# A change to a kernel

A Trainium2 kernel in raw Bass. Each change is traced through the code before it is run; then its result is given, and at the end why.

## The inputs

From the reference program:

~~~python
D_MODEL = 1024
BATCH = 1
SEQ = 2048
DEPTH = 1
HEAD_DIM = 64
N_HEADS_A = 8
N_HEADS_B = 8
WIDTH_A = N_HEADS_A * HEAD_DIM
WIDTH_B = N_HEADS_B * HEAD_DIM
MIX_WIDTH = WIDTH_A + WIDTH_B
IN_SIZES = (WIDTH_A, WIDTH_A, WIDTH_A, WIDTH_B, WIDTH_B, WIDTH_B, MIX_WIDTH)
IN_COLS = sum(IN_SIZES)
DILATED_CONFIGS = ((128, 1), (512, 4), (2048, 16))
BLK = 128
N_BUCKETS = 32
MAX_DISTANCE = 2048
LN_EPS = 1e-5
DEEPNORM_ALPHA = (2.0 * DEPTH) ** 0.25
DEEPNORM_BETA = (8.0 * DEPTH) ** -0.25
kernel_name = "hybrid_dilated_stickbreaking_deepnorm"
_drawn_inputs = setup_inputs
def setup_inputs(seed: int = 0) -> dict:
    key = jax.random.key(seed)
    ks = jax.random.split(key, 10)
    x = jax.random.normal(ks[0], (BATCH, SEQ, D_MODEL), jnp.float32)
    ln0_g = 1.0 + 0.02 * jax.random.normal(ks[1], (D_MODEL,), jnp.float32)
    ln0_b = 0.02 * jax.random.normal(ks[2], (D_MODEL,), jnp.float32)
    col_scale = np.ones((IN_COLS,), np.float32)
    offs = np.concatenate([[0], np.cumsum(IN_SIZES)])
    col_scale[offs[2]:offs[3]] = DEEPNORM_BETA
    col_scale[offs[5]:offs[6]] = DEEPNORM_BETA
    w_in = (jax.random.normal(ks[3], (DEPTH, D_MODEL, IN_COLS), jnp.float32)
            * (D_MODEL ** -0.5) * jnp.asarray(col_scale))
    w_out = (jax.random.normal(ks[4], (DEPTH, MIX_WIDTH, D_MODEL), jnp.float32)
             * (MIX_WIDTH ** -0.5) * DEEPNORM_BETA)
    b_out = 0.02 * jax.random.normal(ks[5], (DEPTH, D_MODEL), jnp.float32)
    ln_g = 1.0 + 0.02 * jax.random.normal(ks[6], (DEPTH, D_MODEL), jnp.float32)
    ln_b = 0.02 * jax.random.normal(ks[7], (DEPTH, D_MODEL), jnp.float32)
    rel_bias = 0.5 * jax.random.normal(ks[8], (N_BUCKETS, N_HEADS_A), jnp.float32)
    return {"x": x, "ln0_g": ln0_g, "ln0_b": ln0_b, "w_in": w_in, "w_out": w_out,
            "b_out": b_out, "ln_g": ln_g, "ln_b": ln_b, "rel_bias": rel_bias}
def setup_inputs(seed=0):
    import zlib
    import numpy as np
    out = dict(_drawn_inputs(seed))
    spreads = {}
    factors = {'ln0_b': 2.73, 'b_out': 3.228, 'ln_g': 2.74, 'ln_b': 2.868, 'rel_bias': 8.0}
    for name, (base, spread) in spreads.items():
        noise = np.random.default_rng([zlib.crc32(name.encode()), seed]).standard_normal(out[name].shape)
        drawn = base * np.exp(spread * noise) if base else spread * noise
        out[name] = __import__('jax').numpy.asarray(drawn.astype(out[name].dtype))
    for name, factor in factors.items():
        out[name] = (out[name] * factor).astype(out[name].dtype)
    return out
~~~

## The kernel

This version passes the check below. Parts that the changes do not touch are left out, as marked.

~~~python
from contextlib import ExitStack
import numpy as np
import concourse.bass as bass
from concourse import mybir
F32 = mybir.dt.float32
F32R = mybir.dt.float32r
ALU = mybir.AluOpType
ACT = mybir.ActivationFunctionType
T = 2048
D = 1024
DH = 64
HEADS = 8
WIDTH = HEADS * DH
IN_COLS = 6 * WIDTH + 2 * WIDTH
GATE_COL = 6 * WIDTH
P = 128
KD = D // P
TB = T // P
CH = 512
NCH = T // CH
QB = CH // P
DILATIONS = (1, 4, 16)
# ... lines 23 to 25 left out
TOE = 3 * P
# ... lines 27 to 31 left out
def at(it, per_turn, n):
    return it * per_turn + n
# ... lines 34 to 67 left out
class Memory:
    def __init__(self, nc, stack):
        self.nc, self.stack = nc, stack
        self.semaphores = []
    def sb(self, name, shape, dtype=F32):
        return self.stack.enter_context(self.nc.sbuf_tensor(name, shape, dtype))
    def ps(self, name, shape=(P, CH)):
        return self.stack.enter_context(self.nc.psum_tensor(name, list(shape), F32))
    def ring(self, name, n, shape, dtype=F32):
        return [self.sb(f"{name}{i}", shape, dtype) for i in range(n)]
    def banks(self, name, n):
        return [self.ps(f"{name}{i}") for i in range(n)]
    def sems(self, name, n):
        return [self.sem(f"{name}{i}") for i in range(n)]
    def sem(self, name):
        self.semaphores.append(self.stack.enter_context(self.nc.semaphore(name)))
        return self.semaphores[-1]
SEGMENTS = (("qk", 3 * WIDTH, 2 * WIDTH, 8), ("vb", 5 * WIDTH, 0, 4), ("va", 2 * WIDTH, 0, 4),
            ("gate", GATE_COL + WIDTH, WIDTH, 4), ("qk", 0, 0, 8), ("gate", GATE_COL, 0, 4))
TILES = [(kind, row + P * j, j) for kind, _, row, tiles in SEGMENTS for j in range(tiles)]
W_TILES = 20
A_TILES = len(TILES) - W_TILES
def front_phase(nc, x, w_tiles, ln_g, ln_b, rel_bias, onehot, toe_d, qk_hi_d, qk_lo_d, gate_d, va_d, dv_d,
                vend_d, wa_d, h_d, ident, mv, rstd, h_hi, h_lo):
    LEAD = 3
    STEPS = NCH * KD
    X_SLOTS, W_SLOTS, ST_SLOTS, ACC_SLOTS, T_SLOTS, V_SLOTS = 8, 3, 2, 4, 2, 2
# ... lines 95 to 112 left out
    with ExitStack() as stack:
# ... lines 114 to 132 left out
        x_loaded = m.sems("x_loaded", X_SLOTS)
# ... lines 134 to 142 left out
        w_first_loaded = m.sems("w_first_loaded", LEAD)
        wa_loaded, wa_stored = m.sems("wa_raw_loaded", A_SLOTS), m.sems("wa_stored", A_SLOTS)
# ... lines 145 to 152 left out
        st_stored = m.sems("st_stored", ST_SLOTS)
# ... lines 154 to 163 left out
        def _(sp):
# ... lines 165 to 169 left out
            def load_w(t):
                if t >= LEAD:
                    sp.wait_ge(w_split, t)
                done = w_first_loaded[t] if t < LEAD else w_loaded
                sp.dma_start(raw_of(t), w_tiles[t]).then_inc(done, 16)
# ... lines 175 to 188 left out
            def store(n):
# ... lines 190 to 193 left out
                done = st_stored[n % ST_SLOTS]
                hi, lo = st[n % ST_SLOTS][:, 0:CH], st[n % ST_SLOTS][:, CH:2 * CH]
                if kind == "qk":
                    sp.dma_start(qk_hi_d[row:row + P, cols], hi).then_inc(done, 16)
                    sp.dma_start(qk_lo_d[row:row + P, cols], lo).then_inc(done, 16)
                elif kind == "gate":
                    sp.dma_start(gate_d[row:row + P, cols], lo).then_inc(done, 16)
                elif kind == "vb":
                    sp.dma_start(dv_d[cols, 2 * j:2 * j + 2, :].rearrange("(b p) h x -> p b (h x)", p=P),
                                 st[n % ST_SLOTS][:].rearrange("p (b y) -> p b y", b=QB)).then_inc(done, 16)
                else:
                    src = st[n % ST_SLOTS][:].rearrange("p (b h x) -> p b h x", b=QB, h=2)
                    for hh in range(2):
                        sp.dma_start(va_d[2 * j + hh, cols, :, :].rearrange("(b p) a d -> p b (a d)", p=P),
                                     src[:, :, hh, :]).then_inc(done, 16)
# ... lines 209 to 254 left out
            for slot in range(ST_SLOTS):
                sp.wait_ge(st_stored[slot], stored_by(len(GROUPS) - ST_SLOTS + slot))
            sp.wait_ge(vend_stored, 16 * 2)
            sp.wait_ge(h_stored, 16 * 4)
            for slot in range(A_SLOTS):
                sp.wait_ge(wa_stored[slot], 32 * A_TILES // A_SLOTS)
        @block.gpsimd
        def _(pool):
# ... lines 263 to 293 left out
        def _(pe):
# ... lines 295 to 366 left out
        def _(act):
# ... lines 368 to 370 left out
            def high_w(t):
# ... lines 372 to 375 left out
                if t >= W_SLOTS:
                    act.wait_ge(proj_done, max(n for n, (u, _) in enumerate(GROUPS) if u == t - W_SLOTS) + 1)
                act.activation(w_hi[w_slot(t)][:], raw_of(t), ACT.Copy).then_inc(w_hi_done, 1)
            def normed(s):
                g, k = divmod(s, KD)
                act.wait_ge(tp_done, s + 1)
                act.activation(tp[s % T_SLOTS][:], tp[s % T_SLOTS][:], ACT.Identity,
                               scale=g_col[:, k:k + 1], bias=b_col[:, k:k + 1]).then_inc(full_done, 1)
                act.wait_ge(full_done, s + 1)
                act.activation(h_hi[g][:, k, :], tp[s % T_SLOTS][:], ACT.Copy).then_inc(hi_done, 1)
            def first(n):
# ... lines 387 to 389 left out
                if kind in ("vb", "va"):
                    v = V_INDEX[n]
                    act.wait_ge(vtp_done, v + 1)
                    dst = st[n % ST_SLOTS][:].bitcast(F32R).rearrange("p (q x) -> p q x", x=2 * DH)
                    src = vtp[v % V_SLOTS][:].rearrange("p (q d) -> p q d", d=DH)
                    act.activation(dst[:, :, 0:DH], src, ACT.Copy).then_inc(first_done, 1)
# ... lines 396 to 424 left out
            for n in range(MAIN, len(GROUPS)):
# ... lines 426 to 443 left out
                if n == VB_LAST + 2:
                    act.wait_ge(vend_tp, 1)
                    act.activation(vend_t[:], tp[0][0:2 * TB, :], ACT.Copy).then_inc(vend_copied, 1)
        @block.vector
        def _(dve):
# ... lines 449 to 469 left out
            def second(n):
                kind = KIND[n]
                dve.wait_ge(first_done, n + 1)
                if kind in ("vb", "va"):
                    v = V_INDEX[n]
                    dst = st[n % ST_SLOTS][:].rearrange("p (q x) -> p q x", x=2 * DH)
                    src = vtp[v % V_SLOTS][:].rearrange("p (q d) -> p q d", d=DH)
# ... lines 477 to 479 left out
                hi, lo = st[n % ST_SLOTS][:, 0:CH], st[n % ST_SLOTS][:, CH:2 * CH]
# ... lines 481 to 485 left out
            def out_of_acc(n):
# ... lines 487 to 491 left out
                if KIND[n] == "va":
# ... lines 493 to 546 left out
                    dve.tensor_tensor(wa_slot(a, 0).bitcast(F32R), wa_slot(a, 0), wa_slot(a, 1),
                                      ALU.subtract).then_inc(wa_split, 1)
        return m.semaphores
class HeadTiles:
    QK_LOADS = 5
    FIRST_LOADS = 2 * QK_LOADS
    def __init__(self, nc, stack, h_hi, h_lo):
# ... lines 554 to 569 stand in the diff
                                     (self.q_hi2, 0, qk_hi_d, q), (self.q_hi2, DH, qk_hi_d, q),
                                     (self.q_lo0, 0, qk_lo_d, q)):
            sp.dma_start(tile[par][half:half + DH, cols].bitcast(F32), src[bass.ds(row, DH), cols]) \
                .then_inc(loaded, 16)
    def load_bias(self, sp, toe_d, head, par):
        for c in range(3):
            flat = toe_d[c, bass.ds(head, 1), :, :].rearrange("o a b -> o (a b)")
            band = flat[:, P - 1:P - 1 + P * (TOE - 1)].rearrange("o (i u) -> (o i) u", u=TOE - 1)
            sp.dma_start(self.bias[par][:, c, :], band[:, 0:2 * P]).then_inc(self.bias_loaded[par], 16)
def stick_phase(nc, spent, heads, a_stored, y_stored, h_hi, h_lo, wa_d, h_d, qk_hi_d, qk_lo_d, gate_d, dv_d, vend_d,
                toe_d, selector, mask, ident, y_d):
    QB_STEPS = NCH * (NCH + 1) // 2 * QB
    UNITS = [(h, g, c) for h in range(HEADS) for g in range(NCH) for c in range(g, -1, -1)]
    STEPS = len(UNITS) * QB
# ... lines 584 to 586 left out
    W_SLOTS, W_IN, Z_SLOTS, T_SLOTS, PART_SLOTS, Q_SLOTS = 12, 4, 2, 2, 4, 3
# ... lines 588 to 590 left out
    FIRST = KD * 3
    H_PIECES = 4
    def keys(n):
# ... lines 594 to 598 left out
    def deal():
        vector = [0.11 + 0.00225 * keys(n) + (0.06 + 0.001 * (CH - P * first_block(n))) for n in range(STEPS)]
        tensor = [0.00091 * keys(n) + 0.00132 * (CH - P * first_block(n)) for n in range(STEPS)]
        low, high = 0.5, 4.0
        for _ in range(50):
# ... lines 604 to 608 left out
        done, out = 0.227 * FIRST, []
        for v, t in zip(vector, tensor):
            done += max(high * v - t, 0.0)
            out.append(min(A_STEPS, int(done / 0.227 + 0.5)))
# ... lines 613 to 617 left out
    def a_group(a):
        kind, row, _ = TILES[W_TILES + a % A_TILES]
# ... lines 620 to 623 left out
    with ExitStack() as stack:
        m = Memory(nc, stack)
        wa_hi = m.ring("wa_hi", 2, [P, KD, P], F32R)
        wa_lo = m.ring("wa_lo", 2, [P, KD, P], F32R)
        st = m.ring("st_a", 2, [P, 2 * CH])
        k_both = m.ring("kb_both", 2, [P, T], F32R)
        q_hi2 = m.ring("qb_hi2", Q_SLOTS, [P, CH], F32R)
        q_lo0 = m.ring("qb_lo0", Q_SLOTS, [P, CH], F32R)
        dv = m.ring("dv", 2, [P, TB, 2 * DH], F32R)
        v_end = m.ring("v_end", 2, [QB, NCH, 2 * DH], F32R)
# ... lines 634 to 645 left out
        k_loaded = [m.sems(f"kb{par}_loaded", NCH) for par in range(2)]
        dv_loaded = [m.sems(f"dv{par}_loaded", NCH) for par in range(2)]
        q_loaded, gate_loaded = m.sems("qb_loaded", Q_SLOTS), m.sems("b_gate_loaded", 2)
        v_end_loaded = m.sems("v_end_loaded", 2)
        sel_loaded, mask_loaded, sel_done = m.sem("sel_loaded"), m.sem("mask_loaded"), m.sem("sel_done")
        zeros_set, q_zeros_set = m.sem("b_zeros_set"), m.sem("b_q_zeros_set")
        wa_loaded, h_loaded = m.sems("wa_loaded", 2), m.sems("h_loaded", 2)
        a_done, a_first, a_second = m.sem("a_done"), m.sem("a_first"), m.sem("a_second")
# ... lines 654 to 659 left out
        def _(sp):
# ... lines 661 to 669 left out
            def load_q(n):
# ... lines 671 to 674 left out
                for dst, src in ((q_hi2[n % Q_SLOTS][0:DH, :], qk_hi_d), (q_hi2[n % Q_SLOTS][DH:P, :], qk_hi_d),
                                 (q_lo0[n % Q_SLOTS][0:DH, :], qk_lo_d)):
                    sp.dma_start(dst.bitcast(F32), src[row:row + DH, cols]).then_inc(q_loaded[n % Q_SLOTS], 16)
# ... lines 678 to 689 left out
            def load_gate(n):
                if n >= 2:
                    sp.wait_ge(y_done, n - 1)
                h, g = divmod(n, NCH)
                sp.dma_start(gate[n % 2][:], gate_d[WIDTH + h * DH:WIDTH + (h + 1) * DH, g * CH:(g + 1) * CH]) \
                    .then_inc(gate_loaded[n % 2], 16)
# ... lines 696 to 711 left out
            def store_a(a):
# ... lines 713 to 715 left out
                hi, lo = st[a % 2][:, 0:CH], st[a % 2][:, CH:2 * CH]
                if kind == "qk":
                    sp.dma_start(qk_hi_d[row:row + P, cols], hi).then_inc(a_stored[a % 2], 16)
                    sp.dma_start(qk_lo_d[row:row + P, cols], lo).then_inc(a_stored[a % 2], 16)
                else:
                    sp.dma_start(gate_d[row:row + P, cols], lo).then_inc(a_stored[a % 2], 16)
            def load_first(upto):
                cols = slice(0, T - CH) if upto < NCH else slice(T - CH, T)
                stored = A_TILES * (upto - 1) + 4
                sp.wait_ge(a_done, A_TILES * (NCH - 1))
                sp.wait_ge(a_stored[stored % 2], a_stored_by(stored))
                heads.load_qk(sp, qk_hi_d, qk_lo_d, 0, 0, heads.first_loaded, cols)
            def load_first_bias():
                heads.load_bias(sp, toe_d, 0, 0)
            later = {}
            def plan(s, what, *args):
                later.setdefault(s, []).append((what, args))
# ... lines 733 to 747 left out
            for n in range(GROUPS):
# ... lines 749 to 751 left out
                if n + 2 < GROUPS:
                    plan(LAST[n] + VALUES_LAG + 4, load_gate, n + 2)
# ... lines 754 to 773 left out
            load_gate(0)
            load_gate(1)
            for s in range(STEPS + VALUES_LAG + 8):
                for what, args in later.get(s, ()):
                    what(*args)
        @block.gpsimd
        def _(pool):
            for semaphore in spent:
                pool.sem_clear(semaphore)
            for slot in range(Q_SLOTS):
                pool.memset(q_lo0[slot][DH:P, :].bitcast(F32), 0.0).then_inc(q_zeros_set, 1)
# ... lines 785 to 791 stand in the diff
        @block.tensor
        def _(pe):
            def scores(n):
                (h, g, c), i = UNITS[n // QB], n % QB
                group = h * NCH + g
                if c == g and i == 0:
                    pe.wait_ge(k_loaded[h % 2][g], 32 * (h // 2 + 1))
# ... lines 799 to 801 left out
                width = keys(n)
                q, k = slice(i * P, (i + 1) * P), slice(c * CH, c * CH + width)
                z = z_ps[n % Z_SLOTS][:, 0:width]
                pe.matmul(z, q_hi2[group % Q_SLOTS][:, q], k_both[h % 2][:, k], start=True, stop=False)
                pe.matmul(z, q_lo0[group % Q_SLOTS][:, q], k_both[h % 2][:, k], start=False, stop=True) \
# ... lines 807 to 817 left out
            def values(n):
# ... lines 819 to 830 left out
                cols = slice(first_block(n) * P, CH)
                pe.wait_ge(lo_done, n + 1)
                pe.matmul(o[:, cols], dv[h % 2][:, c * QB + j, :], WT_hi[n % PART_SLOTS][:, cols],
                          start=False, stop=False)
                pe.matmul(o[:, cols], dv[h % 2][:, c * QB + j, :], WT_lo[n % PART_SLOTS][:, cols],
# ... lines 836 to 864 left out
        def _(act):
# ... lines 866 to 872 left out
            def high_part(n):
                cols = slice(first_block(n) * P, CH)
                act.wait_ge(t_done, n + 1)
                if n >= PART_SLOTS:
                    act.wait_ge(av_done, n - PART_SLOTS + 1)
# ... lines 878 to 884 left out
            def first(a):
                act.wait_ge(a_done, a + 1)
                if a >= 2:
                    act.wait_ge(a_stored[a % 2], a_stored_by(a - 2))
# ... lines 889 to 904 left out
        def _(dve):
# ... lines 906 to 920 left out
            def low_part(n):
                cols = slice(first_block(n) * P, CH)
                dve.wait_ge(hi_done, n + 1)
                if n >= PART_SLOTS:
                    dve.wait_ge(av_done, n - PART_SLOTS + 1)
                dve.tensor_tensor(WT_lo[n % PART_SLOTS][:, cols], t_ps[n % T_SLOTS][:, cols],
                                  WT_hi[n % PART_SLOTS][:, cols].bitcast(F32), ALU.subtract).then_inc(lo_done, 1)
# ... lines 928 to 933 left out
            def second(a):
                dve.wait_ge(a_first, a + 1)
                hi, lo = st[a % 2][:, 0:CH], st[a % 2][:, CH:2 * CH]
                if a_group(a)[0] == "qk":
                    dve.tensor_tensor(lo.bitcast(F32R), acc[a % 2][:], hi, ALU.subtract).then_inc(a_second, 1)
                else:
                    dve.tensor_tensor(lo, acc[a % 2][:], hi, ALU.mult).then_inc(a_second, 1)
            dve.memset(zeros[:], 0.0).then_inc(zeros_set, 1)
            dve.wait_ge(zeros_set, 1)
# ... lines 943 to 945 left out
            for s in range(STEPS + VALUES_LAG + 2):
# ... lines 947 to 953 left out
                if s - VALUES_LAG - 1 in LAST:
                    add_halves(LAST.index(s - VALUES_LAG - 1))
    return [a_stored_by(A_GROUPS - 2 + slot) for slot in range(2)], [16 * GROUPS // 2] * 2
def dilated_phase(nc, heads, a_stored, all_stored, b_stored, all_y_stored, qk_hi_d, qk_lo_d, gate_d, va_d, toe_d, ident, y_d):
    TURN_HEADS = 2
    PAIRS = HEADS // TURN_HEADS
    NTILE = TB
    ORDER = (2, 1, 0)
    def tiles_of(c):
        per = TB // DILATIONS[c]
        return [(r * per + n, r, n) for r in range(DILATIONS[c]) for n in range(per)]
    def make_bunches():
        out = []
        for c in ORDER:
            tiles, size = tiles_of(c), (4 if c == 2 else 2)
            for a in range(0, NTILE, size):
                col, bunch = 0, []
                for idx, r, n in tiles[a:a + size]:
                    nk = 1 if n == 0 else 2
                    bunch.append((c, idx, r, n, nk, col))
                    col += nk * P
                out.append((bunch, col))
        return out
    BUNCHES = make_bunches()
    NB = len(BUNCHES)
    STEPS = TURN_HEADS * NB
    OBANKS = 3 * NTILE // 4
    def bank_of(c, idx):
        return ORDER.index(c) * (NTILE // 4) + idx // 4
    LAG_T, LAG_H, LAG_L, LAG_V, LAG_O = 2, 2, 2, 4, 5
# ... lines 984 to 998 stand in the diff
        o_low = m.ring("oa_low", 2, [P, 4, DH])
        rows = m.ring("rows", 2, [P, 3, NTILE, ROW])
        moved = m.sb("moved", [P, 2, NTILE, ROW])
        neg_m = m.sb("neg_m", [P, NTILE])
        diff = m.sb("diff", [P, 3, NTILE])
        weight = m.sb("weight", [P, 3, NTILE])
        den = m.sb("den", [P, 3, NTILE])
        factor = m.sb("factor", [P, 3, NTILE])
        y_pos = m.sb("y_pos", [P, TB, P])
        term = m.sb("term", [P, TB, DH])
        gate = m.sb("gate_a", [P, T])
        s_ps, t_ps = m.banks("s_ps", 2), m.banks("pt_ps", 2)
# ... lines 1011 to 1017 stand in the diff
        pv_done, low_copied, rows_done = m.sem("pv_done"), m.sem("oa_low_copied"), m.sem("rows_done")
        second_moved, first_moved, rows_back = m.sem("second_moved"), m.sem("first_moved"), m.sem("rows_back")
        sp_passed = m.sem("a_sp_passed")
        passed = m.sem("a_passed")
        small, diff_done, weigh_done = m.sem("small_step"), m.sem("diff_done"), m.sem("weigh_done")
        exp_small = m.sem("exp_small")
        pool_step, merged = m.sem("pool_step"), m.sem("merged")
# ... lines 1025 to 1027 left out
        V_LOADS = (2, 4, 2)
        SMALL = 6
        block = stack.enter_context(nc.Block())
        def run_turns(eng, one_step):
            for s in range(STEPS):
                one_step(0, None, s)
            with eng.Fori(1, PAIRS) as it:
                for s in range(STEPS):
                    one_step(it, it - 1, s)
            for s in range(STEPS, STEPS + max(LAG_O, LAST_WEIGH + 2)):
# ... lines 1038 to 1057 stand in the diff
                    sp.dma_start(y_d[bass.ds(pair * P, P), ch * CH:(ch + 1) * CH],
                                 gate[:, ch * CH:(ch + 1) * CH]).then_inc(y_stored, 16)
# ... lines 1060 to 1068 stand in the diff
                sp.sem_inc(sp_passed, 1)
# ... lines 1070 to 1101 stand in the diff
            pe.sem_inc(pt_done, SCORE_SLOTS)
            pe.sem_inc(pv_done, PART_SLOTS)
            pe.sem_inc(y_done, NCH)
            def scores(it, b):
                par, bunch = b // NB, BUNCHES[b % NB][0]
# ... lines 1107 to 1131 stand in the diff
                last.then_inc(pt_done, 1)
            def values(it, b):
                par, bunch = b // NB, BUNCHES[b % NB][0]
                pe.wait_ge(lo_done, 2 + at(it, STEPS, b + 1))
# ... lines 1136 to 1148 stand in the diff
            def transpose_pair(pair, last_pair=False):
                pe.wait_ge(merged, 1 + at(pair, 2, 1 if last_pair else 2))
                for ch in range(NCH):
                    if last_pair:
                        pe.wait_ge(last_merged, ch + 1)
                    pe.wait_ge(gated, at(pair, NCH, ch + 1))
                    for j in range(4):
# ... lines 1156 to 1161 left out
                if then := behind(it, before, s, STEPS, LAG_T):
                    transpose_weights(*then)
                if then := behind(it, before, s, STEPS, LAG_V):
                    values(*then)
                if s == PAIR_AT and before is not None:
                    transpose_pair(before)
            run_turns(pe, one_step)
# ... lines 1169 to 1182 stand in the diff
            def high_part(it, b):
                width = BUNCHES[b % NB][1]
                act.wait_ge(pt_done, SCORE_SLOTS + at(it, STEPS, b + 1))
                act.wait_ge(pv_done, at(it, STEPS, b + 1))
                act.activation(PT_hi[b % PART_SLOTS][:, 0:width], t_ps[b % 2][:, 0:width], ACT.Copy).then_inc(hi_done, 1)
            def copy_low(it, par, bank, b):
                n = par * OBANKS + bank
                act.wait_ge(pv_done, PART_SLOTS + at(it, STEPS, b + 1))
                act.wait_ge(rows_done, at(it, 2 * OBANKS, n + 1))
                src = o_ps[n % 2][:].rearrange("p (i a d) -> p i a d", i=4, a=2)
                act.activation(o_low[n % 2][:], src[:, :, 1, :], ACT.Copy).then_inc(low_copied, 1)
# ... lines 1194 to 1196 left out
            def one_step(it, before, s):
                if then := behind(it, before, s, STEPS, LAG_O):
                    turn, b = then
                    for bank in BANKS_AFTER[b % NB]:
                        copy_low(turn, b // NB, bank, b)
# ... lines 1202 to 1205 left out
                if s == WEIGH_AT + NB:
# ... lines 1207 to 1213 left out
        def _(dve):
            dve.sem_inc(min_done, 2)
            dve.sem_inc(lo_done, 2)
            dve.sem_inc(rows_done, 2)
            dve.sem_inc(gated, 2)
            def minima(it, b):
                par, bunch = b // NB, BUNCHES[b % NB][0]
                if b % NB == 0:
                    dve.wait_ge(bias_loaded[par], at(it, 48, 48))
                    if not (isinstance(it, int) and it == 0):
                        dve.wait_ge(merged, 1 + at(it, 2, par - 1))
                dve.wait_ge(s_done, at(it, STEPS, b + 1))
                dve.wait_ge(exp_done, at(it, STEPS, b + 1))
# ... lines 1227 to 1233 stand in the diff
            def low_part(it, b):
                width = BUNCHES[b % NB][1]
                dve.wait_ge(hi_done, at(it, STEPS, b + 1))
                dve.wait_ge(pv_done, at(it, STEPS, b + 1))
                dve.tensor_tensor(PT_lo[b % PART_SLOTS][:, 0:width], t_ps[b % 2][:, 0:width],
                                  PT_hi[b % PART_SLOTS][:, 0:width].bitcast(F32), ALU.subtract).then_inc(lo_done, 1)
            def add_halves(it, par, bank, b):
                n = par * OBANKS + bank
                dve.wait_ge(low_copied, 2 + at(it, 2 * OBANKS, n + 1))
                src = o_ps[n % 2][:].rearrange("p (i a d) -> p i a d", i=4, a=2)
                c, quad = ORDER[bank // 4], bank % 4
                dve.tensor_tensor(rows[par][:, c, 4 * quad:4 * quad + 4, 0:DH], src[:, :, 0, :],
                                  o_low[n % 2][:], ALU.add).then_inc(rows_done, 1)
# ... lines 1247 to 1259 left out
            def weigh_sums(it, par):
# ... lines 1261 to 1268 left out
                dve.tensor_tensor(factor[:], weight[:], den[:, 0, :].unsqueeze(1).broadcast_to([P, 3, NTILE]),
# ... lines 1270 to 1276 left out
            def merge_last(ch):
                tiles = slice(4 * ch, 4 * ch + 4)
                out, part = y_pos[:, tiles, DH:P], term[:, tiles, :]
                if ch == 0:
                    dve.wait_ge(merged, 2 * PAIRS)
                    dve.wait_ge(weigh_done, 2 * PAIRS)
                for c in range(3):
                    src = rows[1][:, 0, tiles, 0:DH] if c == 0 else moved[:, c - 1, tiles, 0:DH]
                    share = factor[:, c, tiles].unsqueeze(2).broadcast_to([P, 4, DH])
                    dve.tensor_tensor(out if c == 0 else part, src, share, ALU.mult).then_inc(last_step, 1)
# ... lines 1287 to 1294 left out
            def one_step(it, before, s):
                if s < STEPS:
                    minima(it, s)
                if then := behind(it, before, s, STEPS, LAG_O):
                    turn, b = then
                    for bank in BANKS_AFTER[b % NB]:
                        add_halves(turn, b // NB, bank, b)
                if then := behind(it, before, s, STEPS, LAG_L):
                    low_part(*then)
                for after, small_sums in ((0, weigh_maxima), (1, weigh_sums)):
                    if s == WEIGH_AT + after + NB:
                        small_sums(it, 0)
                    if s == WEIGH_AT + after and before is not None:
                        small_sums(before, 1)
                    if s == STEPS + LAST_WEIGH + after:
# ... lines 1310 to 1314 left out
            for ch in range(NCH):
                merge_last(ch)
                if ch > 0:
                    apply_gate(PAIRS - 1, ch - 1)
            apply_gate(PAIRS - 1, NCH - 1)
        @block.gpsimd
        def _(pool):
            def merge(it, par):
                h = at(it, 2, par)
                pool.wait_ge(weigh_done, h + 1)
                if par == 0:
                    pool.wait_ge(y_done, at(it, NCH, NCH))
                out = y_pos[:, :, par * DH:(par + 1) * DH]
                for c in range(3):
                    src = rows[par][:, 0, :, 0:DH] if c == 0 else moved[:, c - 1, :, 0:DH]
                    share = factor[:, c, :].unsqueeze(2).broadcast_to([P, TB, DH])
                    if c == 0:
                        pool.tensor_tensor(out, src, share, ALU.mult).then_inc(pool_step, 1)
                    else:
                        pool.tensor_tensor(term[:], src, share, ALU.mult).then_inc(pool_step, 1)
                        pool.wait_ge(pool_step, h * 4 + 2 * c)
                        last = pool.tensor_tensor(out, out, term[:], ALU.add)
                        if c == 1:
                            last.then_inc(pool_step, 1)
# ... lines 1339 to 1349 stand in the diff
    HALVES = D // CH
    RAW = 4
    with ExitStack() as stack:
        m = Memory(nc, stack)
        wo_raw = m.ring("wo_raw", RAW, [P, D])
        wo_hi = m.sb("wo_hi", [P, KD, D], F32R)
        wo_lo = m.sb("wo_lo", [P, KD, D], F32R)
        y_sb = m.ring("y_sb", SLOTS, [P, KD, P])
        y_hi = m.ring("y_hi", SLOTS, [P, KD, P], F32R)
        y_lo = m.ring("y_lo", SLOTS, [P, KD, P], F32R)
        base = m.ring("base", SLOTS, [P, D])
        u = m.ring("u", 2, [P, D])
        res = m.ring("res", 2, [P, D])
        g_res, b_res = m.sb("g_res", [P, D]), m.sb("b_res", [P, D])
        b_out_row = m.sb("b_out_row", [P, D])
        g_row, b_row = m.sb("g_row", [P, D]), m.sb("b_row", [P, D])
        stats = m.ring("stats4_", 2, [P, 12])
        mv = m.ring("mv4_", 2, [P, 2])
        rstd = m.ring("rstd4_", 2, [P, 1])
        neg_half = m.sb("neg_half4", [P, 1])
        acc = m.banks("out_ps", SLOTS * HALVES)
        wo_loaded = m.sems("wo_loaded", RAW)
        y_loaded, x_loaded = m.sems("y4_loaded", SLOTS), m.sems("x4_loaded", SLOTS)
# ... lines 1373 to 1381 left out
        stored = m.sems("out_stored", 2)
        block = stack.enter_context(nc.Block())
        @block.sync
        def _(sp):
# ... lines 1386 to 1409 left out
            for row, src in ((g_res, ln0_g), (b_res, ln0_b), (b_out_row, b_out)):
                sp.dma_start(row[:], src.partition_broadcast(P)).then_inc(res_rows_loaded, 16)
# ... lines 1412 to 1415 left out
            for row, src in ((g_row, ln_g), (b_row, ln_b)):
                sp.dma_start(row[:], src.partition_broadcast(P)).then_inc(out_rows_loaded, 16)
# ... lines 1418 to 1423 left out
            for i in range(2):
                sp.wait_ge(stored[i], 16 * TB // 2)
        @block.gpsimd
        def _(pool):
# ... lines 1428 to 1435 left out
        def _(pe):
# ... lines 1437 to 1457 left out
        def _(act):
# ... lines 1459 to 1480 left out
        def _(dve):
# ... lines 1482 to 1543 left out
def build(nc, x, ln0_g, ln0_b, w_tiles, w_out, b_out, ln_g, ln_b, rel_bias, onehot, selector, mask, out):
    toe_d = nc.dram_tensor("toe_d", [3, HEADS, P, TOE], F32)
    qk_hi_d = nc.dram_tensor("qk_hi_d", [4 * WIDTH, T], F32)
    qk_lo_d = nc.dram_tensor("qk_lo_d", [4 * WIDTH, T], F32)
# ... lines 1548 to 1552 left out
    wa_d = nc.dram_tensor("wa_d", [A_TILES, 2, P, KD, P], F32)
    h_d = nc.dram_tensor("h_d", [2, 2, P, KD, CH], F32)
    with ExitStack() as stack:
# ... lines 1556 to 1558 left out
        with ExitStack() as held:
            h_hi = [held.enter_context(nc.sbuf_tensor("h_hi0", [P, KD, CH], F32R))]
            h_lo = [held.enter_context(nc.sbuf_tensor("h_lo0", [P, KD, CH], F32R))]
            with ExitStack() as mixing:
                h_hi.append(mixing.enter_context(nc.sbuf_tensor("h_hi1", [P, KD, CH], F32R)))
                h_lo.append(mixing.enter_context(nc.sbuf_tensor("h_lo1", [P, KD, CH], F32R)))
# ... lines 1565 to 1569 left out
                heads = HeadTiles(nc, held, h_hi[0], h_lo[0])
                between = Memory(nc, held)
                a_stored, b_stored = between.sems("a_stored", 2), between.sems("b_y_stored", 2)
                all_stored, all_y_stored = stick_phase(nc, spent, heads, a_stored, b_stored, h_hi, h_lo, wa_d, h_d, qk_hi_d,
# ... lines 1574 to 1602 left out
~~~

## The check

Each version is built for the chip and then run in the instruction-level simulator with its race detector on. The run must end, and the outputs must be finite and agree with the reference within bounds. A version can fail by a data race, a semaphore race, a deadlock, NaN or inf, wrong values, a read of memory that it has not written, or a refusal by the build. The simulator fills memory that was never written with NaN and refuses most reads of bytes that still belong to an earlier tile.

## Change 1, to the kernel above

~~~diff
--- before.py
+++ after.py
@@ -554,16 +554,27 @@
         m = Memory(nc, stack)
         hi, lo = h_hi[:].rearrange("p k c -> p (k c)"), h_lo[:].rearrange("p k c -> p (k c)")
         self.k_both, self.q_hi2, self.q_lo0 = [hi[:, 0:T]], [hi[:, T:2 * T]], [lo[:, 0:T]]
-        self.bias = [lo[:, T:T + 6 * P].bitcast(F32).rearrange("p (c u) -> p c u", c=3)]
+        self.bias = [lo[:, T + 6 * P * i:T + 6 * P * (i + 1)].bitcast(F32).rearrange("p (c u) -> p c u", c=3)
+                     for i in range(2)]
         self.qk_loaded, self.bias_loaded = m.sems("a_qk_loaded", 2), m.sems("bias_loaded", 2)
         self.first_loaded, self.zeros_set = m.sem("a_first_loaded"), m.sem("a_q_zeros_set")
-    def add_odd(self, nc, stack):
+    def add_others(self, nc, stack):
         m = Memory(nc, stack)
         for tiles, name in ((self.k_both, "k_both"), (self.q_hi2, "q_hi2"), (self.q_lo0, "q_lo0")):
             tiles.append(m.sb(name, [P, T], F32R)[:])
-        self.bias.append(m.sb("bias", [P, 3, 2 * P])[:])
-    def set_zeros(self, pool, par):
-        pool.memset(self.q_lo0[par][DH:P, :].bitcast(F32), 0.0).then_inc(self.zeros_set, 1)
+        self.k_res = {1: m.sb("k_res4", [P, T], F32R)}
+        self.q_hi_res = {1: m.sb("q_hi_res4", [P, T], F32R), 2: m.sb("q_hi_res16", [P, T], F32R)}
+        self.q_lo_res = {1: m.sb("q_lo_res4", [P, T], F32R), 2: m.sb("q_lo_res16", [P, T], F32R)}
+    def set_zeros(self, pool, q_lo):
+        pool.memset(q_lo[DH:P, :].bitcast(F32), 0.0).then_inc(self.zeros_set, 1)
+    def order(self, pool, c, par, done):
+        pairs = [(self.q_hi_res[c][:], self.q_hi2[par]), (self.q_lo_res[c][0:DH], self.q_lo0[par][0:DH])]
+        if c == 1:
+            pairs.append((self.k_res[c][:], self.k_both[par]))
+        for dst, src in pairs:
+            last = pool.tensor_copy(dst.rearrange("p (r m) -> p r m", r=DILATIONS[c]),
+                                    src.bitcast(F32).rearrange("p (m r) -> p r m", r=DILATIONS[c]))
+        last.then_inc(done, 1)
     def load_qk(self, sp, qk_hi_d, qk_lo_d, head, par, loaded, cols=slice(0, T)):
         q, k = head * DH, head * DH + WIDTH
         for tile, half, src, row in ((self.k_both, 0, qk_hi_d, k), (self.k_both, DH, qk_lo_d, k),
@@ -785,7 +796,7 @@
             for n in range(GROUPS):
                 if n == FIRST_FREE:
                     pool.wait_ge(a_done, A_TILES * (NCH - 1))
-                    heads.set_zeros(pool, 0)
+                    heads.set_zeros(pool, heads.q_lo0[0])
                 pool.wait_ge(gate_loaded[n % 2], 16 * (n // 2 + 1))
                 pool.wait_ge(sum_done, n + 1)
                 pool.tensor_tensor(y_sum[n % 2][:], y_sum[n % 2][:], gate[n % 2][:], ALU.mult).then_inc(y_done, 1)
@@ -984,15 +995,15 @@
     WEIGH_AT, PAIR_AT = 4, 13
     LAST_WEIGH = 4
     assert WEIGH_AT + 1 >= LAG_O
-    SCORE_SLOTS, PART_SLOTS = 4, 4
+    NEG_SLOTS, SCORE_SLOTS, PART_SLOTS = 2, 4, 4
     BANKS_AFTER = [[bank for bank in range(OBANKS)
                     if bank in [bank_of(t[0], t[1]) for t in bunch if t[1] % 4 == 3]] for bunch, _ in BUNCHES]
     with ExitStack() as stack:
         m = Memory(nc, stack)
-        heads.add_odd(nc, stack)
+        heads.add_others(nc, stack)
         k_both, q_hi2, q_lo0, bias = heads.k_both, heads.q_hi2, heads.q_lo0, heads.bias
-        v = [m.ring(f"va{c}_", 2, [P, TB, 2 * DH], F32R) for c in range(3)]
-        neg_s = m.ring("neg_s", SCORE_SLOTS, [P, CH])
+        v = [m.sb(f"va{c}", [P, TB, 2 * DH], F32R) for c in range(3)]
+        neg_s = m.ring("neg_s", NEG_SLOTS, [P, CH])
         prob = m.ring("prob", SCORE_SLOTS, [P, CH])
         PT_hi = m.ring("PT_hi", PART_SLOTS, [P, CH], F32R)
         PT_lo = m.ring("PT_lo", PART_SLOTS, [P, CH], F32R)
@@ -1011,7 +1022,8 @@
         o_ps, y_ps = m.banks("oa_ps", 2), m.banks("y_ps", 2)
         move_d = [[nc.dram_tensor(f"move{c}{i}_d", [T, ROW], F32) for i in range(2)] for c in (1, 2)]
         qk_loaded, bias_loaded = heads.qk_loaded, heads.bias_loaded
-        v_loaded = [m.sems(f"va{c}_loaded", 2) for c in range(3)]
+        v_loaded = m.sems("va_loaded", 3)
+        ordered, pool_passed = m.sem("a_ordered"), m.sem("a_pool_passed")
         gate_loaded = m.sem("gate_a_loaded")
         s_done, min_done, exp_done = m.sem("s_done"), m.sem("min_done"), m.sem("exp_done")
         pt_done, hi_done, lo_done = m.sem("pt_done"), m.sem("pt_hi_done"), m.sem("pt_lo_done")
@@ -1038,20 +1050,20 @@
                 one_step(PAIRS - 1, None, s)
         @block.sync
         def _(sp):
-            def load_values(head, par):
+            def load_values(head, c):
                 src = va_d[bass.ds(head, 1), :, :, :].rearrange("o t a d -> (o t) (a d)")
-                for r in (0, 8):
-                    sp.dma_start(v[2][par][:, r:r + 8, :].bitcast(F32),
-                                 src.rearrange("(p r) x -> p r x", r=16)[:, r:r + 8, :]) \
-                        .then_inc(v_loaded[2][par], 16)
-                for r in range(4):
-                    sp.dma_start(v[1][par][:, 4 * r:4 * r + 4, :].bitcast(F32),
-                                 src.rearrange("(n p r) x -> r p n x", p=P, r=4)[r]) \
-                        .then_inc(v_loaded[1][par], 16)
-                for p in (0, DH):
-                    sp.dma_start(v[0][par][p:p + DH].bitcast(F32),
-                                 src.rearrange("(n p) x -> p n x", p=P)[p:p + DH]) \
-                        .then_inc(v_loaded[0][par], 16)
+                if c == 2:
+                    for r in (0, 8):
+                        sp.dma_start(v[2][:, r:r + 8, :].bitcast(F32),
+                                     src.rearrange("(p r) x -> p r x", r=16)[:, r:r + 8, :]).then_inc(v_loaded[2], 16)
+                elif c == 1:
+                    for r in range(4):
+                        sp.dma_start(v[1][:, 4 * r:4 * r + 4, :].bitcast(F32),
+                                     src.rearrange("(n p r) x -> r p n x", p=P, r=4)[r]).then_inc(v_loaded[1], 16)
+                else:
+                    for p in (0, DH):
+                        sp.dma_start(v[0][p:p + DH].bitcast(F32),
+                                     src.rearrange("(n p) x -> p n x", p=P)[p:p + DH]).then_inc(v_loaded[0], 16)
             def finish(pair):
                 for ch in range(NCH):
                     sp.wait_ge(gated, 2 + at(pair, NCH, ch + 1))
@@ -1060,9 +1072,18 @@
                 sp.wait_ge(y_stored, at(pair, 16 * NCH, 16 * NCH))
             def load_gate(pair):
                 sp.dma_start(gate[:], gate_d[bass.ds(pair * P, P), :]).then_inc(gate_loaded, 16)
-            def move(it, par):
+            def load_head(it, par):
+                if par == 1:
+                    if not (isinstance(it, int) and it == 0):
+                        sp.wait_ge(min_done, 2 + at(it, STEPS, 0))
+                else:
+                    sp.wait_ge(min_done, 2 + at(it, STEPS, -NB))
+                heads.load_qk(sp, qk_hi_d, qk_lo_d, at(it, 2, par), par, qk_loaded[par])
+                heads.load_bias(sp, toe_d, at(it, 2, par), par)
+            def rows_of(it, par, c):
+                sp.wait_ge(rows_done, 2 + at(it, 2 * OBANKS, par * OBANKS + bank_of(c, NTILE - 1) + 1))
+            def move_second(it, par):
                 h = at(it, 2, par)
-                sp.wait_ge(rows_done, 2 + at(it, 2 * OBANKS, par * OBANKS + bank_of(2, NTILE - 1) + 1))
                 sp.dma_start(move_d[1][par][:, :].rearrange("(p r) x -> p r x", r=DILATIONS[2]),
                              rows[par][:, 2, :, :]).then_inc(second_moved, 16)
                 sp.wait_ge(merged, h + 1)
@@ -1070,32 +1091,51 @@
                 sp.wait_ge(second_moved, h * 16 + 16)
                 sp.dma_start(moved[:, 1, :, :], move_d[1][par][:, :].rearrange("(n p) x -> p n x", p=P)) \
                     .then_inc(rows_back, 16)
-                sp.wait_ge(rows_done, 2 + at(it, 2 * OBANKS, par * OBANKS + bank_of(1, NTILE - 1) + 1))
+            def move_first(it, par):
                 out = move_d[0][par][:, :].rearrange("(n p r) x -> r p n x", p=P, r=DILATIONS[1])
                 for r in range(DILATIONS[1]):
                     sp.dma_start(out[r], rows[par][:, 1, 4 * r:4 * r + 4, :]).then_inc(first_moved, 16)
+            def move_first_back(it, par):
+                h = at(it, 2, par)
                 sp.wait_ge(first_moved, h * (16 * DILATIONS[1]) + 16 * DILATIONS[1])
                 sp.dma_start(moved[:, 0, :, :], move_d[0][par][:, :].rearrange("(n p) x -> p n x", p=P)) \
                     .then_inc(rows_back, 16)
-            load_values(0, 0)
+            def head(it, par, last=False):
+                start = isinstance(it, int) and it == 0 and par == 0
+                after = (it, 1) if par == 0 else (at(it, 1, 1), 0)
+                after_head = at(it, 2, par + 1)
+                if not (start or last):
+                    load_head(*after)
+                if not start:
+                    sp.wait_ge(pv_done, PART_SLOTS + at(it, STEPS, par * NB))
+                    load_values(at(it, 2, par), 0)
+                rows_of(it, par, 2)
+                if not last:
+                    load_values(after_head, 2)
+                move_second(it, par)
+                if par == 0 and not start:
+                    finish(at(it, 1, -1))
+                    load_gate(it)
+                rows_of(it, par, 1)
+                move_first(it, par)
+                if not last:
+                    load_values(after_head, 1)
+                move_first_back(it, par)
+            load_values(0, 2)
             for slot in range(2):
                 sp.wait_ge(a_stored[slot], all_stored[slot])
                 sp.wait_ge(b_stored[slot], all_y_stored[slot])
-            heads.load_qk(sp, qk_hi_d, qk_lo_d, 1, 1, qk_loaded[1])
-            heads.load_bias(sp, toe_d, 1, 1)
-            load_values(1, 1)
+            load_values(0, 1)
+            load_head(0, 1)
+            load_values(0, 0)
             load_gate(0)
-            with sp.Fori(0, PAIRS - 1) as it:
-                for par in range(2):
-                    move(it, par)
-                    sp.wait_ge(rows_done, 2 + at(it, 2 * OBANKS, (par + 1) * OBANKS))
-                    heads.load_qk(sp, qk_hi_d, qk_lo_d, at(it, 2, 2 + par), par, qk_loaded[par])
-                    heads.load_bias(sp, toe_d, at(it, 2, 2 + par), par)
-                    load_values(at(it, 2, 2 + par), par)
-                finish(it)
-                load_gate(at(it, 1, 1))
-            for par in range(2):
-                move(PAIRS - 1, par)
+            head(0, 0)
+            head(0, 1)
+            with sp.Fori(1, PAIRS - 1) as it:
+                head(it, 0)
+                head(it, 1)
+            head(PAIRS - 1, 0)
+            head(PAIRS - 1, 1, last=True)
             finish(PAIRS - 1)
         @block.tensor
         def _(pe):
@@ -1107,25 +1147,33 @@
                 if b % NB == 0:
                     first = isinstance(it, int) and it == 0
                     if first:
-                        pe.wait_ge(heads.zeros_set, par + 1)
+                        pe.wait_ge(heads.zeros_set, 1 if par == 0 else 4)
                     if first and par == 0:
                         pe.wait_ge(heads.first_loaded, 16 * HeadTiles.FIRST_LOADS)
                     else:
                         pe.wait_ge(qk_loaded[par], at(it, 16 * HeadTiles.QK_LOADS, 16 * HeadTiles.QK_LOADS * par))
+                in_place = isinstance(it, int) and it == 0 and par == 0
+                if bunch[0][1] == 0 and bunch[0][0] > 0 and not in_place:
+                    pe.wait_ge(ordered, at(it, 4, 2 * par - ORDER.index(1) + ORDER.index(bunch[0][0])))
                 pe.wait_ge(min_done, at(it, STEPS, b + 1))
                 for c, idx, r, n, nk, col in bunch:
                     d = DILATIONS[c]
                     q0 = r + d * P * n
                     k0 = r + d * P * (n - nk + 1)
+                    q_hi, q_lo, keys = q_hi2[par], q_lo0[par], k_both[par]
                     q = slice(q0, q0 + d * (P - 1) + 1, d)
                     k = slice(k0, k0 + d * (nk * P - 1) + 1, d)
+                    if c > 0 and not in_place:
+                        q_hi, q_lo, q = heads.q_hi_res[c], heads.q_lo_res[c], slice(idx * P, (idx + 1) * P)
+                    if c == 1 and not in_place:
+                        keys, k = heads.k_res[c], slice((idx - nk + 1) * P, (idx + 1) * P)
                     out = s_ps[b % 2][:, col:col + nk * P]
-                    pe.matmul(out, q_hi2[par][:, q], k_both[par][:, k], start=True, stop=False)
-                    last = pe.matmul(out, q_lo0[par][:, q], k_both[par][:, k], start=False, stop=True)
+                    pe.matmul(out, q_hi[:, q], keys[:, k], start=True, stop=False)
+                    last = pe.matmul(out, q_lo[:, q], keys[:, k], start=False, stop=True)
                 last.then_inc(s_done, 1)
             def transpose_weights(it, b):
                 width = BUNCHES[b % NB][1]
-                pe.wait_ge(exp_done, SCORE_SLOTS + at(it, STEPS, b + 1))
+                pe.wait_ge(exp_done, NEG_SLOTS + at(it, STEPS, b + 1))
                 pe.wait_ge(lo_done, at(it, STEPS, b + 1))
                 for col in range(0, width, P):
                     last = pe.transpose(t_ps[b % 2][:, col:col + P], prob[b % SCORE_SLOTS][:, col:col + P], ident[:])
@@ -1136,13 +1184,13 @@
                 for c, idx, r, n, nk, col in bunch:
                     bank = par * OBANKS + bank_of(c, idx)
                     if idx == 0:
-                        pe.wait_ge(v_loaded[c][par], at(it, 16 * V_LOADS[c], 16 * V_LOADS[c]))
+                        pe.wait_ge(v_loaded[c], at(it, 32 * V_LOADS[c], 16 * V_LOADS[c] * (par + 1)))
                     if idx % 4 == 0:
                         pe.wait_ge(rows_done, at(it, 2 * OBANKS, bank + 1))
                     out = o_ps[bank % 2][:, (idx % 4) * P:(idx % 4 + 1) * P]
                     for kb in range(nk):
                         w = slice(col + kb * P, col + (kb + 1) * P)
-                        vk = v[c][par][:, idx - nk + 1 + kb, :]
+                        vk = v[c][:, idx - nk + 1 + kb, :]
                         pe.matmul(out, PT_hi[b % PART_SLOTS][:, w], vk, start=(kb == 0), stop=False)
                         last = pe.matmul(out, PT_lo[b % PART_SLOTS][:, w], vk, start=False, stop=(kb == nk - 1))
                 last.then_inc(pv_done, 1)
@@ -1169,14 +1217,14 @@
             transpose_pair(PAIRS - 1, last_pair=True)
         @block.scalar
         def _(act):
-            act.sem_inc(exp_done, SCORE_SLOTS)
+            act.sem_inc(exp_done, NEG_SLOTS)
             act.sem_inc(low_copied, 2)
             def weights(it, b):
                 par, bunch = b // NB, BUNCHES[b % NB][0]
                 act.wait_ge(min_done, 2 + at(it, STEPS, b + 1))
                 act.wait_ge(pt_done, at(it, STEPS, b + 1))
                 for c, idx, r, n, nk, col in bunch:
-                    last = act.activation(prob[b % SCORE_SLOTS][:, col:col + nk * P], neg_s[b % SCORE_SLOTS][:, col:col + nk * P],
+                    last = act.activation(prob[b % SCORE_SLOTS][:, col:col + nk * P], neg_s[b % NEG_SLOTS][:, col:col + nk * P],
                                           ACT.Exp, scale=-1.0, bias=rows[par][:, c, idx, DH:DH + 1],
                                           accum_out=rows[par][:, c, idx, DH + 1:DH + 2])
                 last.then_inc(exp_done, 1)
@@ -1227,7 +1275,7 @@
                 dve.sem_inc(passed, 1)
                 for c, idx, r, n, nk, col in bunch:
                     last = dve.tensor_tensor_reduce(
-                        out=neg_s[b % SCORE_SLOTS][:, col:col + nk * P], in0=s_ps[b % 2][:, col:col + nk * P],
+                        out=neg_s[b % NEG_SLOTS][:, col:col + nk * P], in0=s_ps[b % 2][:, col:col + nk * P],
                         in1=bias[par][:, c, (2 - nk) * P:2 * P], scale=-SCALE, scalar=3e38,
                         op0=ALU.add, op1=ALU.min, accum_out=rows[par][:, c, idx, DH:DH + 1])
                 last.then_inc(min_done, 1)
@@ -1339,11 +1387,27 @@
                             pool.wait_ge(pool_step, h * 4 + 3)
                         else:
                             last.then_inc(merged, 1)
+            def order(it, par):
+                turn, other = (it, 0) if par == 1 else (at(it, 1, -1), 1)
+                pool.wait_ge(qk_loaded[par], at(it, 16 * HeadTiles.QK_LOADS, 16 * HeadTiles.QK_LOADS * par))
+                for c in ORDER[:2]:
+                    through = max(n for n in range(NB) if BUNCHES[n][0][0][0] == c) + 1
+                    pool.wait_ge(s_done, at(turn, STEPS, other * NB + through))
+                    pool.sem_inc(pool_passed, 1)
+                    heads.order(pool, c, par, ordered)
             pool.sem_inc(merged, 1)
-            heads.set_zeros(pool, 1)
-            with pool.Fori(0, PAIRS - 1) as it:
+            for q_lo in (heads.q_lo_res[2], heads.q_lo_res[1], heads.q_lo0[1]):
+                heads.set_zeros(pool, q_lo)
+            order(0, 1)
+            merge(0, 0)
+            order(1, 0)
+            with pool.Fori(1, PAIRS - 1) as it:
+                merge(it - 1, 1)
+                order(it, 1)
                 merge(it, 0)
-                merge(it, 1)
+                order(at(it, 1, 1), 0)
+            merge(PAIRS - 2, 1)
+            order(PAIRS - 1, 1)
             merge(PAIRS - 1, 0)
 def output_phase(nc, x, mv_all, rstd_all, y_d, w_out, ln0_g, ln0_b, b_out, ln_g, ln_b, out):
     SLOTS = 4
~~~

### Trace

1. The hunks in order.
 - `HeadTiles`: both biases live in `h_lo0`. `add_others` adds `k_res4`, `q_hi_res4/16` and `q_lo_res4/16`, `set_zeros` takes a tile, and `order` copies on the GpSimd.
 - Stick phase: new call form of `set_zeros`.
 - Dilated setup: `NEG_SLOTS = 2`, one `v` per config, `v_loaded` as three semaphores, new `ordered` and `pool_passed`.
 - sync: `load_values` per config, `load_head`, `rows_of`, a split move, `head`.
 - tensor: `zeros_set` 1 or 4, `ordered` waits, reordered operands, new `v_loaded` counts.
 - scalar and vector: `neg_s` slots and the initial value of `exp_done`.
 - gpsimd: `order` interleaved with `merge`.

2. Bias bounds. `h_lo0` flattens to 8*512 = 4096 columns. The biases take 2048..2815 and 2816..3583, past `q_lo0` at 0..2047. `load_head(0, 1)` writes bias[1] in the dilated block, when only that block uses the tile. It fits.

3. Space, in bytes per partition.
 - Held h tiles 32768; odd tiles 24576; five res tiles 40960; `v` 3*8192 = 24576.
 - `neg_s` 4096; `prob`, `PT_hi`, `PT_lo` 24576; `o_low` 2048.
 - `rows` and `moved` hold 128 groups of `ROW`, at least 66 floats: 33792.
 - Small tiles 832; `y_pos` 8192; `term` 4096; `gate` 8192.
 - Sum 208704. The SBUF page of the Trainium skill gives about 208 KiB, leaving about 4,100. `ident` takes 512, and a `ROW` of 68 would take 1024 more. `ROW` and the few persistent tiles are on left-out lines, but the printed terms fit. The fit stays a small risk.

4. Do the copies match the slices? For c=2, d=16: res column r*128+m comes from 16m+r, and tile idx=r reads idx*128, matching q0=r with step 16. For c=1: res column r*512+m comes from 4m+r, and idx=4r+n starts at r*512+128n, matching q0=r+512n. Keys start at tile idx-nk+1, again the same elements. Keys for c=2 still come from `k_both[par]`. Values match.

5. Who writes every res byte? `q_hi_res` and `k_res` are copied over 128 partitions. `q_lo_res` gets rows 0..63 from the copy and 64..127 from `set_zeros`. `zeros_set` is 1 from the stick phase plus 3 here, so 4 for `par == 1` covers both res tiles and `q_lo0[1]`. Head 0 reads in place and needs only 1. The copies are SBUF to SBUF, legal for GpSimd.

6. Does an increment on only the last copy cover the others? The last c=2 copy touches partitions 0..63 only. The GPSIMD page of the Trainium skill says an instruction completes when all eight cores report, idle ones included; the TensorE page says each Q7 is strict FIFO. A core reports the last copy only after its share of the earlier ones. No copy reads another's output. Closed.

7. Counts of `ordered`. NB = 4+8+8 = 20, STEPS = 40. Head h posts 2h-1 after c=2 and 2h after c=1. The wait `at(it, 4, 2 * par - 1 + ORDER.index(c))` gives 1 and 2 for head 1, 3 and 4 for head 2, 13 and 14 for head 7. All match.

8. Can `order` overwrite a res tile still being read? Its `through` is 4 for c=2 and 12 for c=1. Head 1 waits `s_done` 4 and 12, head 2 waits 24 and 32, head 7 waits 124 and 132. For heads 2 and 7 those are the previous head's last scores from that tile; head 0 reads in place. `qk_loaded[0]` for head 2 is 80, its first load on that semaphore; for `par` 1 at pair 0 it is also 80. Closed.

9. Can `load_head` overwrite a source the GpSimd is still copying? Loading head 2 waits `min_done` 2+40-20 = 22: head 0's 20 minima. Loading head 3 waits 42, all of head 1. Head 1's scores waited for `ordered` 2, and the minima waited for `s_done`, so copies, score reads and bias reads all precede it. Loading head 7 waits 122. Ordered.

10. Single `v`. `rows_of(it, par, 2)` waits for bank 3 (count 4) before the next head's `load_values(.., 2)`; for c=1 it is bank 7 (count 8). `rows_done` follows the PE writes through `add_halves`, after the last reads of `v[c]`. For c=0 the load waits `pv_done` 4+20h, all earlier values. `v_loaded[2]` wants 32 for head 0, 64 for head 1, 256 for head 7, two loads of 16 per head; c=1 wants 64 per head. A later load begins only after the wait for the earlier one has passed, so increments do not mix.

11. `neg_s` with two slots. Minima b waits `exp_done` b+1 from an initial 2, so exponentials through b-2 are finished and slot b%2 is free. Transposes wait 2+b+1, so exponential b is finished. `prob` keeps four slots under `pt_done`. The left-out weigh lines could name `exp_done`, but nothing printed does.

12. Could the moved sync order deadlock? `head(0, 0)` waits for rows, for `merged >= 1`, already posted, and for its own moves. `head(0, 1)` loads head 2 and waits `pv_done` 24. Head 1's c=0 values are needed only at its bunch 12; c=2 and c=1 were issued in the previous `head`. In `head(it, 0)`, `finish(it-1)` needs the transpose at PE step 13, which needs `merged >= 1+2it` from `merge(it-1, 1)`, fed by `weigh_sums` at step 5. Its move back precedes the weighing at steps 24 and 25. It sits inside `head(it, 0)`, after `move_second` and before `move_first`. No cycle.

13. GpSimd order. For pair `it`: `merge(it-1, 1)` near step 5, `order(it, 1)` needed at score step 20 and waiting on scores 4 and 12 of the same turn, `merge(it, 0)` after step 25, `order(it+1, 0)` needed at step 40. Its `y_done` comes from step 13. Merges total 7, so `merged` reaches 8 = 2*PAIRS for `merge_last`. `Fori(1, 3)` covers pairs 1 and 2, and the tail orders head 7. Complete.

14. Buffers behind the split move. `move_second` waits `merged >= h+1`, so heads through h-1 are merged before either part of `moved` is rewritten; `move_first_back` follows on the same engine. `load_gate(it)` follows `finish(it-1)`, whose `y_stored` wait covers the reads of `gate`. `finish` runs for 0, 1, 2 and 3. Closed.

15. Weighing: no fault follows from the printed lines. The riskiest new access is the reload of `k_both[par]` and `q_hi2[par]` while the GpSimd copies them, closed by `min_done` in `load_head` through the PE's `ordered` wait. The remaining doubt is the narrow SBUF margin and the left-out lines. The forecast is a pass.

Verdict before the run: it passes the check (chance of passing: 84 in 100).

### Result

The version failed with a data race.

~~~text
RaceCondition: Single-core race (core 0)
WRITE(q_lo_res4) without proper synchronization with prior op READ(st_a0) that updates a_stored0 to 640, but this WRITE only waited on a_stored0 >= 624. The prior op is SDMA packets on HWDGE queue of SP (qSPDynamicHW) engines 0,1,2,3,4,5,6,7,8,9,10,11,12,13,14,15 (#677 on engine 0).
Prior Instruction I-4734 :  SP DMACopy wait:S[a_second]>=47 out=[dt.float32@gate_d_set+525824:[[2048, 128], [1, 512]]] in=[dt.float32@st_a0_set+512:[[1024, 128], [1, 512]]] queue=qSPDynamicHW mode=Copy oob_is_err=True cce_op=AluOpType.bypass single_packet=False ant_dge_precooked=True  update:S[a_stored0]+=16
Current Instruction I-18554 :  PL Memset out=[dt.float32@q_lo_res4_set+131072:[[2048, 64], [1, 2048]]] mode=Const constant=0  update:S[a_q_zeros_set]++1
~~~

## Trying a fix

The DMA that reads `st_a0` raises `a_stored0` to 640; the GpSimd memset of `q_lo_res4` is only known to follow 624. Counted from the start of `h_hi1`, `wa_hi` and `wa_lo` end at 49152 bytes and `st_a0`, `st_a1` reach 57344. The tiles of `add_others` put `q_lo_res4` on 49152 to 57344, so its zeros can overtake a store of the stick phase. The added `set_zeros` calls set this off: only sync waits for `all_stored` and `all_y_stored`. GpSimd needs both waits before its memsets. Vector has the same gap: head 0's minima need neither, and the new layout moves `neg_s` to 90112 and `rows[0]` up to about 133504, likely over a stored y tile. Its waits also order the first scalar writes, through `min_done`.

~~~diff
--- before.py
+++ after.py
@@ -1265,4 +1265,7 @@
             dve.sem_inc(rows_done, 2)
             dve.sem_inc(gated, 2)
+            for slot in range(2):
+                dve.wait_ge(a_stored[slot], all_stored[slot])
+                dve.wait_ge(b_stored[slot], all_y_stored[slot])
             def minima(it, b):
                 par, bunch = b // NB, BUNCHES[b % NB][0]
@@ -1397,4 +1400,7 @@
                     heads.order(pool, c, par, ordered)
             pool.sem_inc(merged, 1)
+            for slot in range(2):
+                pool.wait_ge(a_stored[slot], all_stored[slot])
+                pool.wait_ge(b_stored[slot], all_y_stored[slot])
             for q_lo in (heads.q_lo_res[2], heads.q_lo_res[1], heads.q_lo0[1]):
                 heads.set_zeros(pool, q_lo)
~~~

The final counts cover both slots of both kinds of store, so neither the memsets nor the copies behind them can overtake a read. The stores were issued in the previous block and need nothing from this one, so the waits cannot deadlock; no count or space total changes. The remaining risk is a second fault hidden behind this early race, such as the one increment for several GpSimd copies in `order`, or a left-out line. Chance of passing: 83 in 100.

The patched version failed with a data race.

~~~text
RaceCondition: Serialization hazard (Pool instruction with Q7 core 0 writing SBUF partitions 64-79 then Pool instruction with Q7 core 4 writing SBUF partitions 64-79): the earlier instruction is Pool instruction #107 and engine Pool is only synchronized with Pool instructions through #104 when the current instruction issues; two Q7 cores both reading, or both writing, the same 16 SBUF partitions at the same time can corrupt data and hang the Pool engine (seen on trn2 hardware). Make the Pool engine wait for the earlier instruction's completion before it issues the current one.
Earlier instruction:
I-18563 :  PL Memset out=[dt.float32@q_lo0_set+131072:[[2048, 64], [1, 2048]]] mode=Const constant=0  update:S[a_q_zeros_set]++1
Current instruction:
I-18567 :  PL TensorCopy out=[dt.float32r@q_hi_res16_set:[[2048, 128], [1, 2048]]] in=[dt.float32@q_hi2_set:[[2048, 128], [1, 16], [16, 128]]] 
~~~

### A second try, on top of the first

The first fault is gone; one it hid now shows. The memset of `q_lo0[1]` starts at partition 64, so Q7 core 0 writes partitions 64-79. The next Pool instruction with data, the first copy of `order(0, 1)`, starts `q_hi_res16` at partition 0, so core 4 writes them. Pool was synchronized only through #104, the memset is #107, and the `qk_loaded` and `s_done` waits of `order` cover no memset. The new `order(0, 1)` call behind `set_zeros` set this off. Pool has to wait for all three memsets: `zeros_set` is 1 from the stick phase plus 3 here, so 4, the count that tensor awaits for head 1. One wait before the first `order` suffices, since every later printed copy and merge operand starts at partition 0 and keeps the same core on the same partitions.

~~~diff
--- before.py
+++ after.py
@@ -1405,4 +1405,5 @@
             for q_lo in (heads.q_lo_res[2], heads.q_lo_res[1], heads.q_lo0[1]):
                 heads.set_zeros(pool, q_lo)
+            pool.wait_ge(heads.zeros_set, 4)
             order(0, 1)
             merge(0, 0)
~~~

The count 4 is reached only when the three memsets have completed, and they wait for nothing that follows them, so the wait closes the hazard without a deadlock. The memsets among themselves all start at partition 64 and share one core mapping. No other count changes. What remains is a third fault later in the run, in `order`, the regrouped sync loads or left-out lines, since the run stopped at the first copy. Chance of passing: 80 in 100.

The patched version passed the check.

The run confirms that both races are gone in the simulator; the patched version was not run on a chip. The GpSimd waits cure both. The vector waits add order that no message asked for: they rest on a guess at where left-out lines put the y tiles, were not tested alone, and hold head 0's minima behind the last stores. By the printed sizes `neg_s` falls on the stick phase's `dv` ring (86016 to 102400), so of these two only `rows[0]`, about 120832 to 133504, could lie on a stored y tile. The first message asked for `a_stored` alone. The memsets and the copies of `order` end at 65536, below every left-out stick tile, so on that layout the GpSimd's `b_stored` waits are not needed in front of them, though the first try says that both are. The byte offsets assume unprinted stacking from `h_hi1`. The memset of `q_lo0[1]` could stand before the GpSimd waits.

## Why change 1 failed

By the DMA page of the Trainium skill, only the full completion count shows that a DMA has finished. Before the change the lone memset likely fell on `h_lo1`, which no final store reads. A chip has nothing to order the first pair either, and gate values could be stored as zeros; how often was not measured. The second rule comes from the message: the cores are counted from the operand's start partition. Before, `merge(0, 0)` followed head 1's scores, which awaited the memset.

The trace in hindsight. Step 5 asked who writes the bytes, never who still reads them under an older name. Step 13 listed the GpSimd work but skipped its opening memsets, and step 6 looked at the cores of the copies alone, not at the memset in front of them.

The printed code showed the first gap: SP waits `a_stored` and `b_stored`, the GpSimd does not. It showed the second too: `set_zeros` starts at `DH`, `order` at partition 0, and no wait between them covers the memset.

If the tiles stack from where `h_hi1` began (the call is left out), the three odd tiles fill 24576 of the 32768 bytes of `h_hi1` and `h_lo1`. The next four of the five res tiles then run past both `wa` rings and over the stick phase's store tiles.

Step 15 held that no fault follows from the printed lines, which is false: the second race stands wholly in them. It named the reloads of `k_both` and `q_hi2` as riskiest; those are ordered. The counts in steps 7 and 8 hold.

To carry over. When a change adds tiles to a phase that reuses freed SBUF, find for each engine's first write to each tile what the bytes held before, and require that the write is ordered after the last access to them, for a DMA as a rule after its full count, for example by the engine's own wait or through another engine that it waits for; a wait on SP alone does not order the GpSimd. Between GpSimd instructions that touch the same partitions from different start partitions, look for a wait that covers the earlier one.
